# A change to a kernel

A Trainium2 kernel in Tile. Each change is traced through the code before it is run; then its result is given, and at the end why.

## The inputs

From the reference program:

~~~python
D_MODEL = 2048
BATCH = 1
SEQ = 1024
DEPTH = 1
ATT_HEAD_DIM = D_MODEL // 16
ATT_HEADS = 8
ATT_KV_HEADS = 2
ATT_WIDTH = ATT_HEADS * ATT_HEAD_DIM
ATT_KV_WIDTH = ATT_KV_HEADS * ATT_HEAD_DIM
WINDOW = 128
ATT_BLOCK = 128
ROPE_THETA = 10000.0
M_HEADS = 4
M_V_DIM = D_MODEL // 8
M_QK_DIM = M_V_DIM // 2
M_WIDTH = M_HEADS * M_V_DIM
M_QK_WIDTH = M_HEADS * M_QK_DIM
M_CHUNK = 64
MIX_WIDTH = ATT_WIDTH + M_WIDTH
IN_SIZES = (ATT_WIDTH, ATT_KV_WIDTH, ATT_KV_WIDTH, M_QK_WIDTH, M_QK_WIDTH, M_WIDTH, M_WIDTH, 4 * M_HEADS)
IN_WIDTH = ATT_WIDTH + 2 * ATT_KV_WIDTH + 2 * M_QK_WIDTH + 2 * M_WIDTH + 4 * M_HEADS
N_EXPERTS = 16
EXPERT_FF = D_MODEL // 2
CAPACITY_FACTOR = 2
EPS = 1e-6
kernel_name = "hymba_style_swa_mlstm_ec_moe_encoder"
_drawn_inputs = setup_inputs
def setup_inputs(seed: int = 0) -> dict:
    key = jax.random.key(seed)
    ks = jax.random.split(key, 16)
    f32 = jnp.float32
    nrm = lambda k, shape, scale: jax.random.normal(k, shape, f32) * scale
    f_bias = jnp.linspace(3.0, 6.0, M_HEADS, dtype=f32)
    gate_noise = nrm(ks[5], (DEPTH, 4, M_HEADS), 0.1)
    b_gates = gate_noise + jnp.stack([jnp.zeros((M_HEADS,), f32), jnp.zeros((M_HEADS,), f32), f_bias, f_bias])[None]
    return {
        "x": nrm(ks[0], (BATCH, SEQ, D_MODEL), 1.0),
        "c": nrm(ks[1], (BATCH, D_MODEL), 1.0),
        "w_ada": nrm(ks[2], (DEPTH, D_MODEL, 6 * D_MODEL), 0.5 * D_MODEL ** -0.5),
        "b_ada": nrm(ks[3], (DEPTH, 6 * D_MODEL), 0.01),
        "w_in": nrm(ks[4], (DEPTH, D_MODEL, IN_WIDTH), D_MODEL ** -0.5),
        "b_gates": b_gates,
        "q_gain": 1.0 + nrm(ks[6], (DEPTH, ATT_HEAD_DIM), 0.1),
        "k_gain": 1.0 + nrm(ks[7], (DEPTH, ATT_HEAD_DIM), 0.1),
        "sink": nrm(ks[8], (DEPTH, ATT_HEADS), 1.0),
        "m_gain": 1.0 + nrm(ks[9], (DEPTH, M_WIDTH), 0.1),
        "w_out": nrm(ks[10], (DEPTH, MIX_WIDTH, D_MODEL), MIX_WIDTH ** -0.5),
        "w_router": nrm(ks[11], (DEPTH, D_MODEL, N_EXPERTS), D_MODEL ** -0.5),
        "w_gate": nrm(ks[12], (DEPTH, N_EXPERTS, D_MODEL, EXPERT_FF), D_MODEL ** -0.5),
        "w_up": nrm(ks[13], (DEPTH, N_EXPERTS, D_MODEL, EXPERT_FF), D_MODEL ** -0.5),
        "w_down": nrm(ks[14], (DEPTH, N_EXPERTS, EXPERT_FF, D_MODEL), EXPERT_FF ** -0.5),
    }
def setup_inputs(seed=0):
    import zlib
    import numpy as np
    out = dict(_drawn_inputs(seed))
    spreads = {}
    factors = {'b_ada': 5.603, 'q_gain': 8.0, 'k_gain': 8.0, 'sink': 8.0, 'm_gain': 4.556}
    for name, (base, spread) in spreads.items():
        noise = np.random.default_rng([zlib.crc32(name.encode()), seed]).standard_normal(out[name].shape)
        drawn = base * np.exp(spread * noise) if base else spread * noise
        out[name] = __import__('jax').numpy.asarray(drawn.astype(out[name].dtype))
    for name, factor in factors.items():
        out[name] = (out[name] * factor).astype(out[name].dtype)
    return out
~~~

## The kernel

This version passes the check below. Parts that the changes do not touch are left out, as marked.

~~~python
import math
from contextlib import ExitStack, nullcontext
import numpy as np
import concourse.bass as bass
import concourse.tile as tile
from concourse import mybir
from concourse._compat import with_exitstack
F32 = mybir.dt.float32
F32R = mybir.dt.float32r
BF = mybir.dt.bfloat16
I32 = mybir.dt.int32
AF = mybir.ActivationFunctionType
OP = mybir.AluOpType
AX = mybir.AxisListType
PSUM = bass.MemoryType.PSUM
D = 2048
S = 1024
DH = 128
KT = D // 128
NT = S // 128
IN_W = 4624
AQ, AK, AV, MQ, MK, MV, MO, MG = 0, 1024, 1280, 1536, 2048, 2560, 3584, 4608
EPS = 1e-6
QSCALE = DH ** -0.5
BIG = 1e30
RING = 14
FIRST = [(i if i < 6 else i + 2, i) for i in range(8)] + [(10, 14), (11, 8), (12, 9), (13, 10), (14, 11),
                                                         (6, 15), (7, 16), (15, 12), (16, 13)]
RB = 1
XTB = 2
XTL = 2
XRB = 2
GROUPS = ((0, 4), (4, 6), (6, 8))
XL = 2
XB = ["acc", "acc", "t", "acc"]
PACE, PACEQ = 1.75, 0.5
YB = 5
NLO = 3
PACES = 1
XTN = 7
AEB = 3
PLAIN = tuple((cc, half) for cc in range(4) for half in range(2))
MIXED = ((0, 0), (2, 0), (0, 1), (2, 1), (1, 0), (3, 0), (1, 1), (3, 1))
DIRECT = ((0, 2), (0, 3))
FIRST_Q = (0, 2, 1, 3)
def _dram(nc, name, shape, dt=F32):
    return nc.dram_tensor(name, shape, dt, kind="Internal").ap()
def view(ap, offset, dims):
    return bass.AP(tensor=ap.tensor, offset=ap.offset + offset, ap=dims)
class Filler:
    def __init__(self):
        self.queue = []
    def add(self, gen):
        self.queue.append(gen)
    def step(self, n=1):
        while n and self.queue:
            try:
                next(self.queue[0])
                n -= 1
            except StopIteration:
                self.queue.pop(0)
    def drain(self):
        while self.queue:
            self.step()
@with_exitstack
def tile_kernel(ctx: ExitStack, tc: tile.TileContext, x, c, w_ada, b_ada, w_in, b_gates, q_gain, k_gain, sink,
# ... lines 67 to 72 left out
    qT_d = _dram(nc, "qT_d", (8, 128, S))
    kT_d = _dram(nc, "kT_d", (2, 128, S))
    v_d = _dram(nc, "v_d", (2, 128, NT, DH))
    mqT_d = _dram(nc, "mqT_d", (4, 128, S))
# ... lines 77 to 89 left out
    consts = ctx.enter_context(tc.tile_pool(name="consts", bufs=1))
    big = ctx.enter_context(tc.tile_pool(name="big", bufs=1))
    mc_cm = tc.tile_pool(name="mixconsts", bufs=1)
    mc = mc_cm.__enter__()
    wp_cm = tc.tile_pool(name="wp", bufs=3)
    wp = wp_cm.__enter__()
    psA = ctx.enter_context(tc.tile_pool(name="psA", bufs=4, space=PSUM))
    psB = ctx.enter_context(tc.tile_pool(name="psB", bufs=2, space=PSUM))
    def rsqrt(dst, src, tmp):
        nc.scalar.activation(tmp, src, AF.Ln)
        nc.scalar.activation(dst, tmp, AF.Exp, scale=-0.5)
        nc.vector.tensor_mul(tmp, dst, dst)
        nc.vector.tensor_mul(tmp, tmp, src)
        nc.vector.tensor_scalar(tmp, tmp, -0.5, 1.5, op0=OP.mult, op1=OP.add)
        nc.vector.tensor_mul(dst, dst, tmp)
    def bank(tag="s", pool=None, dt=F32):
        pool = pool or (psA if tag == "acc" else psB)
        return pool.tile([128, 512], dt, name=tag, tag=tag)
    ident = consts.tile([128, 128], F32, name="ident")
    nc.scalar.dma_start(ident, ident_in)
    ones = consts.tile([128, 128], F32, name="ones")
    nc.vector.memset(ones, 1.0)
    consts.tile([128, 32], F32, name="pad")
    cols = mc.tile([128, 108], F32, name="cols")
    b_col = cols[:, 0:96]
    sc1p = [mc.tile([128, 4], F32, name=f"sc1p{u}") for u in range(4)]
    sh1 = mc.tile([128, 16], F32, name="sh1")
    csil = mc.tile([128, 16], F32, name="csil")
    qg = mc.tile([128, 2], F32, name="qg")
    kg = mc.tile([128, 2], F32, name="kg")
    mean = mc.tile([128, 2], F32, name="mean")
# ... lines 121 to 123 left out
    gb = mc.tile([128, 1], F32, name="gb")
    nc.vector.memset(gb, 0.0)
    maskA = mc.tile([128, 384], F32, name="maskA", tag="maskA")
    sinkb = mc.tile([128, 8], F32, name="sinkb")
    mc.tile([128, 40], F32, name="pad")
    craw = mc.tile([128, 16], F32, name="craw")
    nc.gpsimd.dma_start(craw, view(c, 0, [[16, 128], [1, 16]]))
    ce = mc.tile([128, 16], F32, name="ce")
# ... lines 132 to 135 left out
    rows = mc.tile([108, 128], F32, name="rows")
# ... lines 137 to 144 left out
    nc.vector.tensor_scalar(qg, cols[:, 96:98], QSCALE, None, op0=OP.mult)
    nc.vector.tensor_copy(kg, cols[:, 98:100])
    ada_fill, att_fill = Filler(), Filler()
    nc.scalar.preload_act_table_set("natural_log_exp_and_others")
    mx_cm = tc.tile_pool(name="mx", bufs=1)
    mx = mx_cm.__enter__()
    hp = tc.tile_pool(name="hp", bufs=1)
    hpool = hp.__enter__()
    def quad(slot, dt=F32R):
        pool = hpool if slot > 4 else big if slot in (1, 2, 3) else mx
        return pool.tile([128, 4, S], dt, name=f"quad{slot}", tag=f"quad{slot}")
# ... lines 156 to 160 left out
    def ada_unit(pool, u, rows_at_once, eng, alu):
        acc = pool.tile([128, 512], F32, name="ada_acc", bufs=2 if pool is ae else 1)
        for j0 in range(0, 16, rows_at_once):
            t = pool.tile([128, rows_at_once, 512], F32, name="ada_w")
            eng.dma_start(t, view(w_ada, j0 * 6 * D + u * 512,
                                  [[16 * 6 * D, 128], [6 * D, rows_at_once], [1, 512]]))
            for j in range(rows_at_once):
                k = j0 + j
                if k == 0:
                    alu.tensor_scalar(acc, t[:, j], csil[:, 0:1], None, op0=OP.mult)
                else:
                    alu.scalar_tensor_tensor(acc, t[:, j], csil[:, k:k + 1], acc, op0=OP.mult, op1=OP.add)
            yield None
        yield acc
    def ada_col(pool, u, dst, bcol, plus, rows_at_once, eng, ps=None, alu=nc.vector):
        acc = None
        for acc in ada_unit(pool, u, rows_at_once, eng, alu):
            if acc is None:
                yield
        ps = bank("t") if ps is None else ps
        for b in range(4):
            nc.tensor.matmul(ps[:, b:b + 1], acc[:, b * 128:(b + 1) * 128], ones[:, 0:1], start=True, stop=True)
        nc.vector.scalar_tensor_tensor(dst, ps[:, 0:4], plus, bcol, op0=OP.add, op1=OP.add)
        yield
    def ada_row(pool, u, rows_at_once, eng):
        col = pool.tile([128, 4], F32, name="ada_c", bufs=2)
        yield from ada_col(pool, u, col, b_col[:, 4 * u:4 * u + 4], 0.0, rows_at_once, eng)
        ps = bank("t")
        nc.tensor.transpose(ps[0:4, 0:128], col, ident)
        row = pool.tile([4, 128], F32, name="ada_r", bufs=2)
        nc.vector.tensor_copy(row, ps[0:4, 0:128])
        eng.dma_start(view(mod_d, (u - 8) * 512, [[128, 4], [1, 128]]), row)
        yield
    ae_cm = tc.tile_pool(name="adae", bufs=AEB, side="right")
    ae = ae_cm.__enter__()
    ps_scale = bank("s")
    with tc.tile_pool(name="xp", bufs=1, side="right") as xp:
        epsc = xp.tile([128, 1], F32, name="epsc")
        nc.vector.memset(epsc, EPS)
        def x_scale(i):
            xt = []
            for q in range(2):
                xt.append(xp.tile([128, 1024], F32, name="xt", tag="xt", bufs=XTN))
                nc.sync.dma_start(xt[q], x[i * 128:(i + 1) * 128, q * 1024:(q + 1) * 1024])
            dg = xp.tile([128, 128], F32, name="dg", tag="dg", bufs=3)
            ss = xp.tile([128, 5], F32, name="ss", tag="ss", bufs=4)
            for q in range(2):
                sq = wp.tile([128, 1024], BF, name="ev", tag="ev", bufs=2)
                nc.scalar.activation(sq, xt[q], AF.Square, accum_out=ss[:, q:q + 1])
            nc.vector.tensor_scalar(ss[:, 4:5], ss[:, 0:1], ss[:, 1:2], 1.0 / D, op0=OP.add, op1=OP.mult)
            nc.scalar.activation(ss[:, 2:3], ss[:, 4:5], AF.Ln, bias=epsc)
            nc.vector.tensor_scalar(ss[:, 1:2], ss[:, 4:5], EPS, None, op0=OP.add)
            nc.scalar.activation(ss[:, 2:3], ss[:, 2:3], AF.Exp, scale=-0.5)
            nc.vector.tensor_scalar(ss[:, 3:4], ss[:, 2:3], ss[:, 2:3], ss[:, 1:2], op0=OP.mult, op1=OP.mult)
            nc.vector.tensor_scalar(ss[:, 3:4], ss[:, 3:4], -0.5, 1.5, op0=OP.mult, op1=OP.add)
            nc.vector.tensor_scalar(dg, ident, ss[:, 2:3], ss[:, 3:4], op0=OP.mult, op1=OP.mult)
            return xt, dg
        ahead = [x_scale(i) for i in range(XL)]
        for i in range(NT):
            if i + XL < NT:
                ahead.append(x_scale(i + XL))
            xt, dg = ahead[i]
            for q in range(4):
                ps = bank(XB[(4 * i + q) % len(XB)])
                for j in range(4):
                    k = 4 * q + j
                    nc.tensor.matmul(ps[:, j * 128:(j + 1) * 128], xt[q // 2][:, k % 8 * 128:(k % 8 + 1) * 128], dg, start=True, stop=True)
                p3 = ps.rearrange("p (j n) -> p j n", j=4)
                dst = hh4[q][:, :, i * 128:(i + 1) * 128]
                last_copy = nc.scalar.copy(dst, p3)
                nc.vector.tensor_sub(hl4[q][:, :, i * 128:(i + 1) * 128], p3, dst)
    ap_cm = tc.tile_pool(name="adap", bufs=2)
    ap = ap_cm.__enter__()
    bp_cm = tc.tile_pool(name="bias", bufs=1)
    bp = bp_cm.__enter__()
    gcol = mc.tile([128, 3, 64], F32, name="gcol")
    alb = mc.tile([128, 64], F32, name="alb")
    def gate_prep(pool):
        F, B = slice(0, 32), slice(32, 64)
        def t64(name, n=128, bufs=1):
            return pool.tile([64, n], F32, name=name, tag=name, bufs=bufs)
        gi, gf = t64("gi"), t64("gf")
        for dst, q in ((gi, 0), (gf, 2)):
            nc.sync.dma_start(dst, view(gate_d, 4 * q * S, [[128, 64], [1, 128]]))
        cur = t64("gs", bufs=2)
        nc.vector.tensor_scalar(cur, gf, 0.0, None, op0=OP.min)
        nc.scalar.activation(gf, gf, AF.Abs)
        nc.scalar.activation(gf, gf, AF.Exp, scale=-1.0)
        nc.vector.tensor_scalar(gf, gf, 1.0, None, op0=OP.add)
        nc.scalar.activation(gf, gf, AF.Ln)
        nc.vector.tensor_sub(cur, cur, gf)
        yield
        def scan(cur, op):
            s = 1
            while s < 128:
                nxt = t64("gs", bufs=2)
                nc.vector.tensor_tensor(nxt[F, s:], cur[F, s:], cur[F, :128 - s], op)
                nc.vector.tensor_copy(nxt[F, :s], cur[F, :s])
                nc.vector.tensor_tensor(nxt[B, :128 - s], cur[B, :128 - s], cur[B, s:], op)
                nc.vector.tensor_copy(nxt[B, 128 - s:], cur[B, 128 - s:])
                cur, s = nxt, 2 * s
            return cur
        cur = scan(cur, OP.add)
        b = t64("gb")
        nc.vector.tensor_copy(b, cur)
        yield
        a = t64("ga")
        nc.vector.tensor_sub(a, gi, b)
        M = scan(a, OP.max)
        red = t64("gr", 2)
        nc.vector.tensor_copy(red[F, 0:1], b[F, 127:128])
        nc.vector.tensor_copy(red[F, 1:2], M[F, 127:128])
        nc.vector.tensor_copy(red[B, 0:1], b[B, 0:1])
        nc.vector.tensor_copy(red[B, 1:2], M[B, 0:1])
        nc.sync.dma_start(view(red_d, 0, [[1, 64], [64, 2]]), red)
        rt = t64("grt", 16).rearrange("p (a c) -> p a c", a=2)
        for d in range(2):
            nc.sync.dma_start(rt[32 * d:32 * d + 4], view(red_d, 32 * d, [[8, 4], [64, 2], [1, 8]]))
        yield
        mp = t64("gmp", 9)
        nc.vector.memset(mp, 0.0)
        for i in range(8):
            nc.vector.scalar_tensor_tensor(mp[0:4, i + 1:i + 2], mp[0:4, i:i + 1], rt[0:4, 1, i:i + 1],
                                           rt[0:4, 0, i:i + 1], op0=OP.max, op1=OP.add)
            j = 7 - i
            nc.vector.scalar_tensor_tensor(mp[32:36, j:j + 1], mp[32:36, j + 1:j + 2], rt[32:36, 1, j:j + 1],
                                           rt[32:36, 0, j:j + 1], op0=OP.max, op1=OP.add)
        nc.sync.dma_start(view(mp_d, 0, [[8, 4], [1, 8]]), mp[0:4, 0:8])
        nc.sync.dma_start(view(mp_d, 32, [[8, 4], [1, 8]]), mp[32:36, 1:9])
        mcol = t64("gmc", 4)
        nc.sync.dma_start(mcol[:, 0:1], mp_d)
        yield
        nc.vector.tensor_scalar(M, M, mcol[:, 0:1], None, op0=OP.max)
        nc.sync.dma_start(M_d, M)
        nc.vector.tensor_max(mcol[:, 1:2], mcol[:, 0:1], red[:, 1:2])
        nc.vector.tensor_scalar(mcol[:, 2:3], mcol[:, 1:2], -1.0, None, op0=OP.mult)
        nc.scalar.activation(mcol[:, 3:4], mcol[:, 0:1], AF.Exp, bias=mcol[:, 2:3])
        nc.sync.dma_start(al_d, mcol[:, 3:4])
        e = t64("gf")
        nc.scalar.activation(e, M, AF.Exp, bias=mcol[:, 0:1], scale=-1.0)
        nc.sync.dma_start(e_d, e)
        nc.vector.tensor_add(b, b, M)
        nc.scalar.activation(b, b, AF.Exp, scale=-1.0)
        es = t64("gi")
        nc.scalar.activation(es, a, AF.Exp, bias=mcol[:, 2:3])
        nc.sync.dma_start(alb, view(al_d, 0, [[0, 128], [1, 64]]))
        yield
        ps = bank("t")
        for i, t in enumerate((a, b, es)):
            nc.tensor.transpose(ps[:, i * 64:(i + 1) * 64], t, ident[0:64, 0:64])
        nc.vector.tensor_copy(gcol.rearrange("p a b -> p (a b)"), ps[:, 0:192])
        yield
    def paired(t, x, put):
        return t.rearrange("p (x h d) -> p x h d" if put else "p (h x d) -> p x h d", x=2, h=2)[:, x]
    def split(raw, kt, width, scale, perm=False):
        n = raw.shape[1]
        hi = wp.tile([128, n, width], F32R, name="w_hi", tag="w_hi")
        lo = wp.tile([128, n, width], F32R, name="w_lo", tag="w_lo")
        if scale is None:
            nc.scalar.copy(hi, raw)
            nc.vector.tensor_sub(lo, raw, hi)
            return hi, lo
        for j in range(n):
            k = kt + j
            s = scale[k // 4][:, k % 4:k % 4 + 1]
            r, h, l = raw[:, j, :width], hi[:, j], lo[:, j]
            parts = [(r, h, l)]
            if perm:
                parts = [(paired(r, x, False), paired(h, x, True), paired(l, x, True)) for x in range(2)]
            for r, h, l in parts:
                nc.scalar.mul(h, r, s)
                nc.vector.scalar_tensor_tensor(l, r, s, h, op0=OP.mult, op1=OP.subtract)
        return hi, lo
    def bias_step(accv, raw, kt):
        for j in range(raw.shape[1]):
            s = sh1[:, kt + j:kt + j + 1]
            if kt + j == 0:
                nc.vector.tensor_scalar(accv, raw[:, j], s, None, op0=OP.mult)
            else:
                nc.vector.scalar_tensor_tensor(accv, raw[:, j], s, accv, op0=OP.mult, op1=OP.add)
    def load_w(pool, col0, width, kt, n, name, bufs=None):
        raw = pool.tile([128, n, width], F32, name=name, tag=name, bufs=bufs)
        nc.sync.dma_start(raw, view(w_in, kt * 128 * IN_W + col0, [[IN_W, 128], [128 * IN_W, n], [1, width]]))
        return raw
    def bias_cols(accv, nsub, perm=False):
        if perm:
            acc0, accv = accv, bp.tile([128, 256], F32, name="accq", tag="accq", bufs=1)
            for x in range(2):
                nc.scalar.copy(paired(accv, x, True), paired(acc0, x, False))
        ps = bank("t")
        for sub in range(nsub):
            nc.tensor.matmul(ps[:, sub:sub + 1], accv[:, sub * 128:(sub + 1) * 128], ones[:, 0:1],
                             start=True, stop=True)
        col = mc.tile([128, 2], F32, name="bcol", tag="bcol", bufs=4)
        nc.scalar.copy(col[:, 0:nsub], ps[:, 0:nsub])
        return col
    def mm3(ps, ah, al, bh, bl, start, stop):
        nc.tensor.matmul(ps, ah, bh, start=start, stop=False)
        nc.tensor.matmul(ps, ah, bl, start=False, stop=False)
        return nc.tensor.matmul(ps, al, bh, start=False, stop=stop)
    def accv_tile(width):
        t = bp.tile([128, 512], F32, name="accv", tag="accv", bufs=2)
        return t[:, 0:width]
    def block_T(col0, evac, shifted=True, before=None, pace=PACE, perm=False):
        nsub = 2
        accs = [[bank("acc") for _ in range(2)] for _ in range(nsub)]
        accv = accv_tile(nsub * 128) if shifted else None
        col = None
        for kk in range(8):
            kt = 2 * kk
            if before:
                before(kk)
            raw = load_w(wp, col0, 256, kt, 2, "w_raw", bufs=4)
            if shifted:
                bias_step(accv, raw, kt)
                if kk == 7:
                    col = bias_cols(accv, nsub, perm)
            hi, lo = split(raw, kt, nsub * 128, sc1p, perm)
            for sub in range(nsub):
                for half in range(2):
                    for j in range(2):
                        cs = slice(sub * 128, (sub + 1) * 128)
                        ts = slice(half * 512, (half + 1) * 512)
                        mm3(accs[sub][half], hi[:, j, cs], lo[:, j, cs], hh[kk][:, j, ts], hl[kk][:, j, ts],
                            kt + j == 0, kt + j == KT - 1)
            ada_fill.step(int((kk + 1) * pace) - int(kk * pace))
            att_fill.step(1 + kk % 2)
        for half in range(2):
            for sub in range(nsub):
                evac(sub, half, accs[sub][half], col[:, sub:sub + 1] if shifted else None)
    def ev_tile():
        return wp.tile([128, 512], F32, name="ev", tag="ev", bufs=2)
    def block_N(col0, dst):
        accv = accv_tile(512)
        brow = bp.tile([128, 512], F32, name="brow", tag="brow", bufs=1)
        for th in range(2):
            accs = [bank("acc") for _ in range(4)]
            for kt in range(KT):
                raw = load_w(wp, col0, 512, kt, 1, "w_raw", bufs=4)
                hi, lo = split(raw, kt, 512, sc1p)
                if th == 0:
                    bias_step(accv, raw, kt)
                    if kt == KT - 1:
                        ps = bank("t")
                        nc.tensor.matmul(ps, ones, accv, start=True, stop=True)
                        nc.scalar.copy(brow, ps)
                for tt in range(4):
# ... lines 408 to 410 left out
                if kt % 2:
                    ada_fill.step(1 + (kt % 8 == 3))
                    att_fill.step(1 + (kt % 4 == 3))
            for tt in range(4):
                o = ev_tile()
# ... lines 416 to 418 left out
    def keep(base):
        def evac(sub, half, ps, col):
            o = ev_tile()
            nc.scalar.copy(o, ps)
            nc.scalar.dma_start(raw_d[base + 2 * sub + half], o)
        return evac
    def scale_unit(kk):
        if kk % 2 == 0:
            u = kk // 2
            for _ in ada_col(ae, 4 + u, sc1p[u], b_col[:, 16 + 4 * u:20 + 4 * u], 1.0, 2, nc.sync, ps_scale[:, 4 * u:4 * u + 4]):
                pass
    block_T(AK, keep(0), shifted=False, before=scale_unit, perm=True)
    for u in range(4):
        ada_fill.add(ada_col(ae, u, sh1[:, 4 * u:4 * u + 4], b_col[:, 4 * u:4 * u + 4], 0.0, 2, nc.sync))
    block_T(AV, keep(4), shifted=False, pace=3)
    with tc.tile_pool(name="early", bufs=1, side="right") as ep:
        graw = ep.tile([128, KT, 16], F32, name="graw")
        nc.scalar.dma_start(graw, view(w_in, MG, [[IN_W, 128], [128 * IN_W, KT], [1, 16]]))
        zero = ep.tile([128, 128], F32, name="zero")
        nc.gpsimd.memset(zero, 0.0)
        gw = ep.tile([128, KT, 128], F32R, name="gw")
# ... lines 440 to 458 left out
    def with_shift(col0, width, base, evac, perm=False):
        nsub = max(width // 128, 1)
        accv = accv_tile(width)
        for kk in range(8):
            t = ap.tile([128, 2, 512], F32, name="ada_w")
            raw = t[:, :, 0:width]
            nc.sync.dma_start(raw, view(w_in, kk * 256 * IN_W + col0, [[IN_W, 128], [128 * IN_W, 2], [1, width]]))
            bias_step(accv, raw, 2 * kk)
            if kk % 2:
                yield
        if width < 128:
            acc16, accv = accv, bp.tile([128, 128], F32, name="accp", tag="accp", bufs=1)
            nc.vector.memset(accv, 0.0)
            for g in range(4):
                nc.vector.tensor_copy(accv[:, 32 * g:32 * g + 4], acc16[:, 4 * g:4 * g + 4])
        col = bias_cols(accv, nsub, perm)
        if width < 128:
            nc.vector.tensor_add(col[:, 0:1], col[:, 0:1], gb)
        yield
        for half in range(2):
            for sub in range(nsub):
                t = ev_tile()
                nc.sync.dma_start(t, raw_d[base + 2 * sub + half])
                if width < 128:
                    t2 = ev_tile()
                    nc.sync.dma_start(t2[0:112], raw_d[base + half, 16:128])
                    nc.vector.tensor_add(t[0:112], t[0:112], t2[0:112])
                evac(sub, half, t, col[:, sub:sub + 1])
                yield
    rope = {}
    def head_evac(gain, base):
        ys, y2s = {}, {}
        def evac(sub, half, ps, col):
            rp = rope["pool"]
            y = ys[sub, half] = rp.tile([128, 512], F32, name="y", tag="y", bufs=YB)
            nc.scalar.activation(y, ps, AF.Identity, bias=col)
            y2 = y2s[sub] = ev_tile()
            nc.scalar.activation(y2, y, AF.Square)
            if sub == 0:
                return
            if half == 0:
                y2s["ps"] = bank("s")
            pss = y2s["ps"]
            for i in range(4):
                for x in range(2):
                    nc.tensor.matmul(pss[:, 8 * half + 2 * i:8 * half + 2 * i + 2], y2s[x][:, i * 128:(i + 1) * 128], mean,
                                     start=x == 0, stop=x == 1)
            if half == 0:
                return
            cs, sn = rope["cos"], rope["sin"]
            r = rp.tile([128, 3, 16], F32, name="r", tag="r", bufs=2)
            nc.vector.tensor_scalar(r[:, 0], pss[:, 0:16], EPS, None, op0=OP.add)
            rsqrt(r[:, 1], r[:, 0], r[:, 2])
            for half in range(2):
                ts = slice(half * 512, (half + 1) * 512)
                rb = rp.tile([128, 8, 64], F32, name="rb", tag="rb", bufs=RB)
                nc.scalar.copy(rb, r[:, 1, 8 * half:8 * half + 8, None].to_broadcast([128, 8, 64]))
                pr = bank("s")
                for b in range(4):
                    nc.tensor.transpose(pr[:, b * 128:(b + 1) * 128],
                                        rb[:, 2 * b:2 * b + 2].rearrange("p h d -> p (h d)"), ident)
                y = [ys[x, half] for x in range(2)]
                for x in range(2):
                    nc.vector.scalar_tensor_tensor(y[x], y[x], gain[:, x:x + 1], pr, op0=OP.mult, op1=OP.mult)
                for x in range(2):
                    a = rp.tile([128, 512], F32, name="a", tag="a", bufs=2)
                    b = rp.tile([128, 512], F32, name="b", tag="b", bufs=2)
                    nc.gpsimd.tensor_mul(a, y[x], cs[:, ts])
                    nc.vector.tensor_mul(b, y[1 - x], sn[:, ts])
                    (nc.gpsimd.tensor_add if x else nc.gpsimd.tensor_sub)(a, a, b)
                    for h in range(2):
                        nc.sync.dma_start(base(h)[64 * x:64 * x + 64, ts], a[64 * h:64 * h + 64])
        return evac
    def gate_evac(sub, half, ps, col):
        nc.scalar.activation(ps, ps, AF.Identity, bias=col)
        for q in range(4):
            nc.sync.dma_start(gate_d[4 * q:4 * q + 4, half * 512:(half + 1) * 512], ps[32 * q:32 * q + 4])
    def v_evac(sub, half, ps, col):
        rp = rope["pool"]
        nc.scalar.activation(ps, ps, AF.Identity, bias=col)
        pv = bank("s")
        for b in range(4):
            nc.tensor.transpose(pv[:, b * 128:(b + 1) * 128], ps[:, b * 128:(b + 1) * 128], ident)
        o = rp.tile([128, 512], F32, name="a", tag="a", bufs=2)
        nc.vector.tensor_copy(o, pv)
        nc.sync.dma_start(v_d[sub, :, half * 4:half * 4 + 4, :], o)
    for u in range(8, 24):
        ada_fill.add(ada_row(ap, u, 2, nc.sync))
    with tc.tile_pool(name="rope", bufs=1, side="right") as rp:
        with tc.issue_after(last_copy.ins):
            for g in range(4):
                nc.scalar.dma_start(gb[32 * g:32 * g + 4], view(b_gates, 4 * g, [[1, 4], [1, 1]]))
            nc.scalar.dma_start(maskA, near)
            nc.scalar.dma_start(sinkb, view(sink, 0, [[0, 128], [1, 8]]))
        cosS = rp.tile([128, S], F32, name="cosS")
        nc.scalar.dma_start(cosS, cosT)
        sinS = rp.tile([128, S], F32, name="sinS")
        nc.scalar.dma_start(sinS, sinT)
        rope.update(pool=rp, cos=cosS, sin=sinS)
        att_fill.add(with_shift(MG, 16, 8, gate_evac))
        att_fill.add(gate_prep(rp))
        att_fill.add(with_shift(AV, 256, 4, v_evac))
        att_fill.add(with_shift(AK, 256, 0, head_evac(kg, lambda h: kT_d[h]), True))
        for b in range(4):
            block_T(AQ + 256 * b, head_evac(qg, lambda h, b=b: qT_d[2 * b + h]), perm=True, pace=PACEQ)
        att_fill.drain()
    at_cm = tc.tile_pool(name="att", bufs=2, side="right")
    at = at_cm.__enter__()
    def attention():
        for g in range(2):
            kT = at.tile([128, S], F32, name="kT", tag="kT", bufs=1)
            nc.sync.dma_start(kT, kT_d[g])
            vS = at.tile([128, NT, DH], F32, name="vS", tag="vS", bufs=1)
            nc.sync.dma_start(vS, v_d[g])
            for n in range(NT):
                lo, hi = max(n - 1, 0), min(n + 2, NT)
                nk = (hi - lo) * 128
                m0 = (lo - (n - 1)) * 128
                q = at.tile([128, 4, 128], F32, name="q", tag="q")
                nc.sync.dma_start(q, view(qT_d, 4 * g * 128 * S + n * 128, [[S, 128], [128 * S, 4], [1, 128]]))
                yield
                st = at.tile([128, 5, 4], F32, name="st", tag="st")
                P = []
                for h in range(4):
                    ps = bank("s")
                    nc.tensor.matmul(ps[:, 0:nk], q[:, h], kT[:, lo * 128:hi * 128], start=True, stop=True)
                    p = at.tile([128, 384], F32, name="P", tag="P", bufs=4)
                    nc.vector.tensor_tensor_reduce(p[:, 0:nk], ps[:, 0:nk], maskA[:, m0:m0 + nk], 1.0,
                                                   sinkb[:, 4 * g + h:4 * g + h + 1], op0=OP.add, op1=OP.max,
                                                   accum_out=st[:, 0, h:h + 1])
                    P.append(p)
                    if h % 2:
                        hs = slice(h - 1, h + 1)
                        nc.vector.tensor_scalar(st[:, 1, hs], st[:, 0, hs], -1.0, None, op0=OP.mult)
                        nc.vector.tensor_sub(st[:, 2, hs], sinkb[:, 4 * g + h - 1:4 * g + h + 1], st[:, 0, hs])
                        nc.scalar.activation(st[:, 2, hs], st[:, 2, hs], AF.Exp)
                        for e in (h - 1, h):
                            nc.scalar.activation(P[e][:, 0:nk], P[e][:, 0:nk], AF.Exp, bias=st[:, 1, e:e + 1],
                                                 accum_out=st[:, 3, e:e + 1])
                        nc.vector.tensor_add(st[:, 3, hs], st[:, 3, hs], st[:, 2, hs])
                        nc.vector.reciprocal(st[:, 4, hs], st[:, 3, hs])
                        for e in (h - 1, h):
                            nc.scalar.mul(P[e][:, 0:nk], P[e][:, 0:nk], st[:, 4, e:e + 1])
                        yield
                PT = []
                for b in range(hi - lo):
                    pp = bank("t")
                    for h in range(4):
                        nc.tensor.transpose(pp[:, h * 128:(h + 1) * 128], P[h][:, b * 128:(b + 1) * 128], ident)
                    t = at.tile([128, 512], F32, name="PT", tag="PT", bufs=3)
                    if b == 1:
                        nc.vector.tensor_copy(t, pp)
                    else:
                        nc.scalar.copy(t, pp)
                    PT.append(t)
                    yield
                po = bank("t")
                for b in range(hi - lo):
                    nc.tensor.matmul(po, vS[:, lo + b], PT[b], start=b == 0, stop=b == hi - lo - 1)
                o = at.tile([128, 4, 128], F32, name="ao", tag="ao", bufs=1)
                nc.scalar.copy(o.rearrange("p h t -> p (h t)"), po)
                nc.sync.dma_start(view(mix_d, 4 * g * 128 * S + n * 128, [[S, 128], [128 * S, 4], [1, 128]]), o)
                yield
    for b in range(2):
        def mk_evac(sub, half, ps, col, b=b):
            o = ev_tile()
            nc.scalar.activation(o, ps, AF.Identity, bias=col)
            nc.scalar.dma_start(mkT_d[2 * b + sub, :, half * 512:(half + 1) * 512], o)
        def mq_evac(sub, half, ps, col, b=b):
            o = ev_tile()
            nc.vector.tensor_scalar(o, ps, col, QSCALE, op0=OP.add, op1=OP.mult)
            nc.scalar.dma_start(mqT_d[2 * b + sub, :, half * 512:(half + 1) * 512], o)
        block_T(MK + 256 * b, mk_evac)
        if b == 0:
            att_fill.add(attention())
        block_T(MQ + 256 * b, mq_evac)
    for b in range(2):
        block_N(MV + 512 * b, lambda t, b=b: mv_d[t * 128:(t + 1) * 128, b * 512:(b + 1) * 512])
    last_sigmoid = [None]
    for b in range(4):
        def mo_evac(sub, half, ps, col, b=b):
            o = ev_tile()
            last_sigmoid[0] = nc.scalar.activation(o, ps, AF.Sigmoid, bias=col)
            nc.scalar.dma_start(smo_d[2 * b + sub, :, half * 512:(half + 1) * 512], o)
        block_T(MO + 256 * b, mo_evac)
    att_fill.drain()
    ada_fill.drain()
    with tc.issue_after(last_sigmoid[0].ins):
# ... lines 647 to 654 left out
    def mix_tile(k, raw=None):
        if raw is None:
            raw = work[:, 2 + k % 2]
            nc.sync.dma_start(raw, mix_d[k])
        for i in range(2):
            h, l = (t[:, k % 8] for t in parts4[i])
            r = raw[:, i * 512:(i + 1) * 512]
            nc.scalar.copy(h, r)
            nc.vector.tensor_sub(l, r, h)
        return [[t[:, k % 8] for t in p] for p in parts4]
    raw_load = [None]
    def out_block(tg, nb, mixes, k0, accs=None, tts=range(4)):
# ... lines 667 to 670 left out
        for k in range(8):
            raw = wp.tile([128, 1, 512], F32, name="w_raw", tag="w_raw", bufs=4)
# ... lines 673 to 684 left out
    def mlstm(ml):
        msk = ml.tile([128, 2, 128], F32, name="msk", tag="msk", bufs=1)
        nc.sync.dma_start(msk, after)
        for h in range(4):
            qT = ml.tile([128, S], F32, name="mqT", tag="mqT")
            nc.sync.dma_start(qT, mqT_d[h])
            kT = ml.tile([128, S], F32, name="mkT", tag="mkT")
            nc.sync.dma_start(kT, mkT_d[h])
            V = ml.tile([128, NT, 257], F32, name="mV", tag="mV")
            nc.sync.dma_start(V[:, :, 0:256], view(mv_d, h * 256, [[1024, 128], [128 * 1024, NT], [1, 256]]))
            nc.gpsimd.memset(V[:, :, 256:257], 1.0)
            E = ml.tile([128, 2, S], F32, name="mE", tag="mE", bufs=1)
            nc.sync.dma_start(E, view(M_d, h * S, [[0, 128], [4 * S, 2], [1, S]]))
            qe = ml.tile([128, 2, S], F32, name="mqe", tag="mqe", bufs=1)
            nc.sync.dma_start(qe, view(e_d, h * S, [[0, 128], [4 * S, 2], [1, S]]))
            smo = ml.tile([128, 2, S], F32, name="msm", tag="msm")
            nc.sync.dma_start(smo, view(smo_d, 2 * h * 128 * S, [[S, 128], [128 * S, 2], [1, S]]))
            ke = ml.tile([128, 2, S], F32, name="mke", tag="mke")
            C = ml.tile([128, 2, NT, 257], F32, name="mC", tag="mC")
            hs = ml.tile([128, NT, 256], F32, name="mh", tag="mh")
            st = ml.tile([128, 8, NT], F32, name="mst", tag="mst", bufs=2)
# ... lines 706 to 730 left out
            for i in range(NT - 1):
                for d in range(2):
# ... lines 733 to 735 left out
                    pu = bank("s" if d else "t")
                    nc.tensor.matmul(pu[:, 0:257], ke[:, d, c * 128:(c + 1) * 128], V[:, c], start=True, stop=True)
                    if i == 0:
                        nc.vector.tensor_copy(C[:, d, n], pu[:, 0:257])
# ... lines 740 to 743 left out
            for g in range(2):
                hf = slice(g * 512, (g + 1) * 512)
                pq = bank("s")
                for i in range(4):
                    cs = slice((4 * g + i) * 128, (4 * g + i + 1) * 128)
                    nc.tensor.matmul(pq[:, i * 128:(i + 1) * 128], kT[:, cs], qT[:, cs], start=True, stop=True)
                for d in range(2):
                    nc.vector.tensor_mul(E[:, d, hf], E[:, d, hf], pq)
                yield
            for c in range(NT):
                cs = slice(c * 128, (c + 1) * 128)
                pn = []
                for d in range(2):
                    p = bank("s" if d else "t")
                    inter = c > 0 if d == 0 else c < NT - 1
                    nc.tensor.matmul(p[:, 0:257], E[:, d, cs], V[:, c], start=True, stop=not inter)
                    if inter:
                        nc.tensor.matmul(p[:, 0:257], qe[:, d, cs], C[:, d, c], start=False, stop=True)
                    pn.append(p)
                    nc.vector.tensor_copy(st[:, d, c:c + 1], p[:, 256:257])
# ... lines 764 to 768 left out
                t1 = ml.tile([128, 256], F32, name="mt1", tag="mt1", bufs=2)
# ... lines 770 to 796 left out
    with tc.tile_pool(name="ml", bufs=1, side="right") as ml:
# ... lines 798 to 815 left out
    rt = ctx.enter_context(tc.tile_pool(name="route", bufs=1, side="right"))
    ew = ctx.enter_context(tc.tile_pool(name="ew", bufs=8, side="right"))
    chunks, left, extra = {}, [], []
    def order(e, w):
        return MIXED if e + w == 0 else PLAIN
# ... lines 821 to 827 left out
    def load_next(eng=nc.sync):
# ... lines 829 to 831 left out
        n, slot = FIRST[n] if n < len(FIRST) else (n, (n - len(FIRST)) % RING)
# ... lines 833 to 837 left out
        if slot < 8:
            raw = ew.tile([128, 2, 1024], F32, name="ew", tag="ew")
# ... lines 840 to 845 left out
    o3_cm = tc.tile_pool(name="o3", bufs=2, side="right")
    o3 = o3_cm.__enter__()
    rw = mc.tile([128, 384], F32, name="maskA", tag="maskA")
# ... lines 849 to 851 left out
    ridx = o3.tile([32, 1], I32, name="ridx", bufs=1)
# ... lines 853 to 857 left out
    mcols = o3.tile([128, 32], F32, name="mcols", bufs=1)
    nc.vector.tensor_copy(mcols, pt[:, 0:32])
    pr = rt.tile([128, KT, 16], F32, name="hits", tag="hits", bufs=2)
    nc.vector.tensor_mul(pr, wr, mcols[:, 0:16, None].to_broadcast([128, KT, 16]))
    prs = o3.tile([128, 16], F32, name="prs", bufs=1)
    nc.vector.tensor_reduce(prs, pr.rearrange("p k e -> p e k"), axis=AX.X, op=OP.add)
    pt = bank("t")
    nc.tensor.matmul(pt[:, 0:16], ones, prs, start=True, stop=True)
    lbias = o3.tile([128, 16], F32, name="lbias", bufs=1)
    nc.vector.tensor_copy(lbias, pt[:, 0:16])
    nc.vector.tensor_scalar(mcols[:, 16:32], mcols[:, 16:32], 1.0, None, op0=OP.add)
    nc.vector.tensor_mul(wr, wr, mcols[:, 16:32, None].to_broadcast([128, KT, 16]))
    wr2 = o3.tile([128, KT, 32], F32R, name="wr2", bufs=1)
    nc.scalar.copy(wr2[:, :, 0:16], wr)
    nc.vector.tensor_sub(wr2[:, :, 16:32], wr, wr2[:, :, 0:16])
    fold = o3.tile([32, 16], F32, name="fold", bufs=1)
    nc.vector.tensor_add(fold, ident[0:32, 0:16], ident[0:32, 16:32])
    lgT = o3.tile([32, 4, 128], F32, name="lgT", bufs=1)
    sh2x = rt.tile([128, 16], F32, name="sh2x")
    sc2x = rt.tile([128, 16], F32, name="sc2x")
# ... lines 878 to 880 left out
    def borrowed(pool, name):
        t = pool.tile([128, D], F32, name=name, tag=name)
        extra.append(t.rearrange("p (a b) -> p a b", a=2))
    borrowed(rt, "g2b")
    ssq = o3.tile([128, NT, 4], F32, name="ssq", bufs=1)
    rs = rt.tile([128, 4, NT], F32, name="rs")
    aff = rt.tile([128, NT, 16], F32, name="aff")
    place = rt.tile([128, NT, 2], BF, name="place")
    info = rt.tile([128, NT, 16, 6], BF, name="info")
    rem = o3.tile([128, 4, 16], F32, name="rem", bufs=1)
    rrem = o3.tile([128, 4], F32, name="rrem", bufs=1)
    rpart = o3.tile([128, 4, 3], BF, name="rpart", bufs=1)
    iot = rt.tile([128, 128], F32, name="iot")
    nc.gpsimd.iota(iot, pattern=[[1, 128]], base=0, channel_multiplier=0, allow_small_or_imprecise_dtypes=True)
    pcol = o3.tile([128, 1], F32, name="pcol", bufs=1)
    nc.gpsimd.iota(pcol, pattern=[[0, 1]], base=0, channel_multiplier=1, allow_small_or_imprecise_dtypes=True)
    for i in range(NT):
        nc.gpsimd.memset(place[:, i, 0:1], float(128 * i))
        nc.gpsimd.tensor_copy(place[:, i, 1:2], pcol)
    before = rt.tile([128, 128], BF, name="before")
    nc.gpsimd.memset(before, 1.0)
    nc.gpsimd.affine_select(before, before, pattern=[[-1, 128]], compare_op=OP.is_gt, fill=0.0, base=0,
                            channel_multiplier=1)
    r_fill = Filler()
    def affinities(g):
# ... lines 906 to 910 left out
        L = aff[:, gs]
        ps = bank("t")
        for i in range(n):
            nc.tensor.matmul(ps[:, i * 16:(i + 1) * 16], lgT[:, (gs.start + i) % 4], fold, start=True, stop=True)
        nc.vector.tensor_mul(L, ps[:, 0:n * 16].rearrange("p (t e) -> p t e", e=16),
                             rs[:, 2, gs, None].to_broadcast([128, n, 16]))
# ... lines 917 to 936 left out
    def spread(e, t0, t1):
        ps = bank("s")
        for i in range(t0, t1):
            nc.tensor.transpose(ps[:, (i - t0) * 128:(i - t0 + 1) * 128], aff[:, i, e:e + 1].to_broadcast([128, 128]),
                                ident)
        return ps
    def count(cnt, e, i, row, own, t0, t1, c):
        a = aff[:, i, e:e + 1]
        def add(part, op, c):
            hits = rt.tile([128, 512], BF, name="hits", bufs=2)
            nc.vector.tensor_scalar(hits[:, part], row[:, part], a, 0.0, op0=op, op1=OP.add,
                                    accum_out=cnt[:, i, c:c + 1])
# ... lines 949 to 955 left out
        hits = rt.tile([128, 512], BF, name="hits", bufs=2)
        nc.vector.scalar_tensor_tensor(hits[:, 0:128], row[:, k:k + 128], a, before, op0=OP.is_equal, op1=OP.mult,
                                       accum_out=cnt[:, i, 2:3])
    def rank(cnt, e, groups, g):
        t0, t1 = groups[g]
        for h in range(g + 1):
            row = spread(e, *groups[h])
            for i in range(0 if h == g else t0, t1):
                own = groups[h][0] <= i < groups[h][1]
                count(cnt, e, i, row, own, *groups[h], 3 + (h if i >= groups[h][1] else h - 1))
                yield
    cnt = rt.tile([128, NT, 5], F32, name="cnt")
    nc.gpsimd.memset(cnt, 0.0)
    def run(gen):
        for _ in gen:
            pass
    split_x = [None]
    def residual(t, nb, xr):
# ... lines 974 to 976 left out
        xh = o3.tile([128, 512], F32R, name="xTh", bufs=XTB)
        xl = o3.tile([128, 512], F32R, name="xTl", bufs=XTL)
        split_x[0] = nc.scalar.copy(xh, ps)
        nc.vector.tensor_sub(xl, ps, xh)
        sq = rt.tile([128, 512], BF, name="hits", bufs=2)
# ... lines 982 to 993 left out
    for tg, nb, tts in [(tg, nb, range(4)) for tg in range(2) for nb in range(4)][:-1] + [(1, 3, (0, 1)), (1, 3, (2, 3))]:
# ... lines 995 to 998 left out
        for k, accs in enumerate(out_block(tg, nb, mixes, 8, held if first_block else None, tts)):
# ... lines 1000 to 1003 left out
            if 4 <= k < 4 + len(tts):
# ... lines 1005 to 1008 left out
                else:
                    xr = o3.tile([128, 512], F32, name="xr", bufs=XRB)
# ... lines 1011 to 1014 left out
        for xr, acc in zip(pre, accs):
# ... lines 1016 to 1050 left out
    tp = ctx.enter_context(tc.tile_pool(name="top", bufs=1, side="right"))
    tri = tp.tile([128, 128], BF, name="tri")
    nc.gpsimd.memset(tri, 1.0)
    nc.gpsimd.affine_select(tri, tri, pattern=[[1, 128]], compare_op=OP.is_ge, fill=0.0, base=0, channel_multiplier=-1)
    onb = tp.tile([128, 128], BF, name="onb")
    nc.gpsimd.memset(onb, 1.0)
    slot = tp.tile([128, NT, 16], F32, name="slot")
    left.append(quad(2, F32))
    mo_p = ctx.enter_context(tc.tile_pool(name="moe", bufs=1))
    borrowed(mo_p, "y")
    borrowed(mo_p, "hT")
    mo_p.tile([128, 24], F32, name="pad")
# ... lines 1063 to 1067 left out
    def select(tp):
        flip = tp.tile([128, 128], F32, name="flip")
# ... lines 1070 to 1072 left out
        buf = tp.tile([64, 256], F32, name="affT")
        best = tp.tile([64, 128], F32, name="best")
# ... lines 1075 to 1088 left out
        while n > 16:
# ... lines 1090 to 1092 left out
            bT = tp.tile([128, 32], F32, name="bT")
            nc.scalar.copy(bT[:, 0:n], pt[:, n:2 * n])
            pr = bank("s")
            nc.tensor.matmul(pr[0:n, 0:128], bT[:, 0:n], flip, start=True, stop=True)
            top = tp.tile([32, 128], F32, name="top", bufs=2)
            chain.append(nc.vector.tensor_max(top[0:n], best[0:n], pr[0:n, 0:128]))
            yield
            d = 64
            while n == 32 and d:
                a, nxt = top, tp.tile([32, 128], F32, name="top", bufs=2)
# ... lines 1103 to 1108 left out
        least = tp.tile([16, 1], F32, name="least")
# ... lines 1110 to 1113 left out
        ge = tp.tile([128, NT + 1, 2, 16], BF, name="ge")
# ... lines 1115 to 1119 left out
        ppv = pp[:, 0:256].rearrange("p (i a e) -> p i a e", a=2, e=16)
        nc.tensor.matmul(pp[:, 0:288], tri, ge.rearrange("p i a e -> p (i a e)"), start=True, stop=False)
        for j in range(NT):
            if j + 1 < NT:
# ... lines 1124 to 1127 left out
        rk = tp.tile([128, NT, 2, 16], F32, name="rk")
# ... lines 1129 to 1132 left out
    def prep(e, p):
        oh = mo_p.tile([128, NT, 128], BF, name="oh")
# ... lines 1135 to 1143 left out
        mt = mo_p.tile([128, 12], F32, name="mt", bufs=3)
        idx = mo_p.tile([128, 1], I32, name="idx", bufs=3)
        xg = mo_p.tile([128, D], F32, name="xg")
        def gather(to, rows, at):
            return nc.gpsimd.indirect_dma_start(out=to, out_offset=None, in_=rows,
                                                in_offset=bass.IndirectOffsetOnAxis(ap=at[:, :1], axis=0))
# ... lines 1150 to 1153 left out
        else:
            for q in FIRST_Q:
                at = mo_p.tile([128, 1], I32, name=f"idx{q}")
# ... lines 1157 to 1172 left out
    def tokens_T(p, after=None, first=False):
        p["xh"], p["xl"], p["tmp"] = {}, {}, {}
        for q in FIRST_Q if first else range(4):
            xh = mo_p.tile([128, 4, 128], F32R, name=f"xh{q}")
            xl = mo_p.tile([128, 4, 128], F32R, name=f"xl{q}")
            ps = bank("t")
            tmp = mo_p.tile([128, 512], F32, name="xtmp", bufs=2)
# ... lines 1180 to 1197 left out
    def chunk(e, w, cc, half, direct=False):
# ... lines 1199 to 1202 left out
        for j in range(2):
# ... lines 1204 to 1206 left out
            hi = mo_p.tile([128, 1024], F32R, name="ehi", bufs=4)
            lo = mo_p.tile([128, 1024], F32R, name="elo", bufs=NLO)
# ... lines 1209 to 1221 left out
        acc, (first, last) = p["acc"][w], (order(e, w)[0], order(e, w)[-1])
# ... lines 1223 to 1233 left out
    def gated(p):
        yt = p["y"] = mo_p.tile([128, D], F32, name="y", tag="y")
        for q in range(2):
            nc.scalar.activation(yt[:, q * 512:(q + 1) * 512], p["acc"][0][q], AF.Silu)
    def hidden(p):
        yt, p["hid"] = p["y"], []
        for q in range(2):
            hid = yt[:, 1024 + q * 512:1024 + (q + 1) * 512]
            nc.vector.tensor_mul(hid.rearrange("t (j p) -> t p j", j=4),
                                 p["acc"][1][q].rearrange("t (p j) -> t p j", j=4),
                                 yt[:, q * 512:(q + 1) * 512].rearrange("t (p j) -> t p j", j=4))
            p["hid"].append(hid)
    def hidden_T(p):
        p["hh"], p["hl"] = [], []
        hT = mo_p.tile([128, 2, 2, 4, 128], F32R, name="hT", tag="hT")
# ... lines 1249 to 1259 left out
    def down(e, p, side):
        y = p["y"]
        if not g2b:
            g2b.append(rt.tile([128, D], F32, name="g2b", tag="g2b"))
# ... lines 1264 to 1283 left out
    first.drain()
    first.add(tokens_T(P[0], first=True))
    first.drain()
    run(select(tp))
# ... lines 1288 to 1332 left out
_INS = ["x", "c", "w_ada", "b_ada", "w_in", "b_gates", "q_gain", "k_gain", "sink", "m_gain", "w_out", "w_router",
# ... lines 1334 to 1343 left out
    after = np.stack([np.where(t >= s, 0.0, BIG), np.where(t <= s, 0.0, BIG)], 1).astype(f)
# ... lines 1345 to 1348 left out
def bind(nc, inputs):
    arrays, args = {}, []
    given = [(n, np.ascontiguousarray(inputs[n])) for n in _INS] + list(_constants().items())
    for name, a in given:
        a = np.ascontiguousarray(a)
        arrays[f"in_{name}_dram"] = a
        args.append(nc.dram_tensor(f"in_{name}_dram", a.shape, mybir.dt.from_np(a.dtype), kind="ExternalInput").ap())
    args.append(nc.dram_tensor("out_0_dram", (1, S, D), F32, kind="ExternalOutput").ap())
    return arrays, args
def kernel(**inputs):
    import concourse.bacc as _bacc
    from concourse.bass_utils import run_bass_kernel_spmd as _run
    nc = _bacc.Bacc("TRN2", target_bir_lowering=False, num_devices=1)
    arrays, args = bind(nc, inputs)
    with tile.TileContext(nc, schedule_with_timeline_sim=True) as tc:
        tile_kernel(tc, *args)
    r = _run(nc, [arrays], core_ids=[0])
    return r.results[0]["out_0_dram"]
~~~

## The check

Each version is built for the chip and then run in the instruction-level simulator with its race detector on. The run must end, and the outputs must be finite and agree with the reference within bounds. A version can fail by a data race, a semaphore race, a deadlock, NaN or inf, wrong values, a read of memory that it has not written, or a refusal by the build. The simulator fills memory that was never written with NaN and refuses most reads of bytes that still belong to an earlier tile. Tile gives a tile its slot at its first write; tiles of one tag take their slots in the order in which the code first writes them, while other ready work may be reordered; a deadlock over slots is found when the kernel is built. The race detector takes semaphore waits and drains, with what follows from them, as order. Queue order serves between TensorE's matmuls and transposes, except in the row-tile case below; on another engine it does not order a compute instruction's write after an earlier compute instruction's read, whatever the distance. It also counts as data races, when nothing orders them, two engines on one PSUM bank and 32-partition quadrant, reads included; two matmuls from different row tiles of one tiling mode into one bank and quadrant; and two Pool instructions in which different Q7 cores both read or both write the same 16 partitions, the cores being counted from each operand's start partition. A wait on an engine's compute instruction covers its earlier compute instructions. Most reads of SBUF or PSUM bytes last written under another tensor's name are refused, padding included.

## Change 1, to the kernel above

~~~diff
--- before.py
+++ after.py
@@ -242,6 +242,7 @@
         gi, gf = t64("gi"), t64("gf")
         for dst, q in ((gi, 0), (gf, 2)):
             nc.sync.dma_start(dst, view(gate_d, 4 * q * S, [[128, 64], [1, 128]]))
+        yield
         cur = t64("gs", bufs=2)
         nc.vector.tensor_scalar(cur, gf, 0.0, None, op0=OP.min)
         nc.scalar.activation(gf, gf, AF.Abs)
@@ -276,7 +277,8 @@
         rt = t64("grt", 16).rearrange("p (a c) -> p a c", a=2)
         for d in range(2):
             nc.sync.dma_start(rt[32 * d:32 * d + 4], view(red_d, 32 * d, [[8, 4], [64, 2], [1, 8]]))
-        yield
+        for _ in range(3):
+            yield
         mp = t64("gmp", 9)
         nc.vector.memset(mp, 0.0)
         for i in range(8):
@@ -289,7 +291,8 @@
         nc.sync.dma_start(view(mp_d, 32, [[8, 4], [1, 8]]), mp[32:36, 1:9])
         mcol = t64("gmc", 4)
         nc.sync.dma_start(mcol[:, 0:1], mp_d)
-        yield
+        for _ in range(3):
+            yield
         nc.vector.tensor_scalar(M, M, mcol[:, 0:1], None, op0=OP.max)
         nc.sync.dma_start(M_d, M)
         nc.vector.tensor_max(mcol[:, 1:2], mcol[:, 0:1], red[:, 1:2])
@@ -304,7 +307,8 @@
         es = t64("gi")
         nc.scalar.activation(es, a, AF.Exp, bias=mcol[:, 2:3])
         nc.sync.dma_start(alb, view(al_d, 0, [[0, 128], [1, 64]]))
-        yield
+        for _ in range(3):
+            yield
         ps = bank("t")
         for i, t in enumerate((a, b, es)):
             nc.tensor.transpose(ps[:, i * 64:(i + 1) * 64], t, ident[0:64, 0:64])
@@ -555,10 +559,10 @@
         sinS = rp.tile([128, S], F32, name="sinS")
         nc.scalar.dma_start(sinS, sinT)
         rope.update(pool=rp, cos=cosS, sin=sinS)
+        att_fill.add(with_shift(AV, 256, 4, v_evac))
+        att_fill.add(with_shift(AK, 256, 0, head_evac(kg, lambda h: kT_d[h]), True))
         att_fill.add(with_shift(MG, 16, 8, gate_evac))
         att_fill.add(gate_prep(rp))
-        att_fill.add(with_shift(AV, 256, 4, v_evac))
-        att_fill.add(with_shift(AK, 256, 0, head_evac(kg, lambda h: kT_d[h]), True))
         for b in range(4):
             block_T(AQ + 256 * b, head_evac(qg, lambda h, b=b: qT_d[2 * b + h]), perm=True, pace=PACEQ)
         att_fill.drain()
~~~

### Trace

1. The hunks, in order.
 - gate_prep: a `yield` after the gi/gf loads from `gate_d`.
 - Three yields replace one after the `red_d` → `rt` loads.
 - The same after the `mp_d` → `mcol` load.
 - The same after the `al_d` → `alb` load, before the `bank("t")` transposes.
 - The queue order becomes AV, AK, MG, gate_prep instead of MG, gate_prep, AV, AK. Shared tags are accv, ada_w, ev, bcol, y, a, b, r, rb, accq and banks s and t.
 No shape, operand or address changes.

2. Counting steps. `att_fill.step(1 + kk % 2)` gives 1,2,1,2,1,2,1,2 = 12 per block_T, so 48 over the four AQ blocks, with block ends after 12, 24, 36 and 48. A 256-wide with_shift yields 4 (odd kk) + 1 + 4 = 9 times; MG yields 4 + 1 + 2 = 7. gate_prep yielded 6 and now yields 1+1+1+3+3+3+1 = 13. `StopIteration` does not spend n.
 Old: MG 1-7, gate 8-13, AV 14-22, AK 23-31.
 New: AV 1-9, AK 10-18, MG 19-25, gate 26-38. All end before 48, and `att_fill.drain()` closes the rest anyway.

3. Does an AK evacuation straddle a block end? The y tiles of the first three calls live until the fourth, and `bufs=YB` is 5. A block end writes four more, so a straddle would need up to seven slots and deadlock. AK loads are steps 10-13, the column 14, evacs 15, 16, 17, 18. Block 0 ends after 12, while AK is still loading and holds no y. Block 1 has kk0: 13; kk1: 14, 15; kk2: 16; kk3: 17, 18. All four evacs fall before block 1's own evac. Closed by the count.

4. ev has 2 slots. AK sub 0 holds y2 across a yield; the next trip writes t, `activation(y, ps, ...)` releases t, then y2 takes its slot. Peak is 2. Between steps 15 and 18 block_T runs only load, bias, split and matmuls, and the ada filler takes no ev. The bank in `y2s["ps"]` is held from step 16 to 18; one s bank remains for pr, and nothing else takes s in that span. Closed.

5. AV evacs are steps 6-9, inside block 0. Each takes one ev, one s bank and one "a" tile and retains none across its yield.

6. accv, bufs=2. AV holds one over steps 1-5 beside block 0's. AK's is first written at step 10 (kk6) and lives to step 14; block 0's ends at kk7 before block 1's is written at kk0. Peak 2. MG's is written at 19 (kk4 of block 1) and ends at 23 (kk7), beside block 1's. Peak 2. accq has one slot: AK uses it at step 14 and block 1 at kk7, each within one bias_cols call. accp is MG's alone.

7. MG straddles block 1's end: half 0 is step 24, half 1 is step 25 in block 2. What is held? Only col, tag bcol with bufs=4, beside block 1's col: two live. t and t2 are released by the DMAs of `gate_evac`, which come before the yield, so block 1's evac finds both ev slots in time. t2 rows 0:112 are written and only those are read.

8. Are sources written before their reads? sh1 was already needed by the first with_shift at the same point. cosS, sinS, gb and kg are written before the queue is filled. `raw_d` slots 0-7 come from keep(0) and keep(4); the MG slots are written in lines left out that precede the fillers and do not change. `gate_d` is written at 24 and 25 and read at 26, the right program order, which Tile turns into waits.

9. Longer gaps in gate_prep. M (gs), a, b, red, mcol and mp stay live across yields. The last gs tile is M; no new gs tile follows. `t64("gf")` and `t64("gi")` reuse tags whose old tiles were last read before. No other code in the rope pool uses g* tags. The block 2 end at 36 falls in gate_prep, where of the rope pool's tags head_evac touches y, r, rb, a, b only. The t bank is taken after the yields, at step 38, and read by the gcol copy before the final yield. The ada fillers keep no t bank across a yield.

10. Consumers: gcol, alb, M_d and e_d serve the later mLSTM part (partly left out); kT_d and v_d serve attention. All are written by the drain inside the rope block, before those readers. Footprints per tag are unchanged, so space is unchanged.

11. Weighing: the riskiest change is the moved AK evacuation against five y slots and two ev slots; steps 15-18 lie wholly within block 1, as `att_fill.step(1 + kk % 2)` fixes. MG's straddle holds only a bcol slot. Data flow and arithmetic are the same. The forecast is a pass.

Verdict before the run: it passes the check (chance of passing: 94 in 100).

### Result

The version passed the check.

## Why change 1 passed

A near version deadlocked:

~~~text
DeadlockException: Deadlock detected!
Tile maskA_11457 (needed by I-11458, InstDMACopy from kernel.py::854) is waiting for a slot of tag 'maskA' (without tag= or offset=, a tile's tag is its name) of pool 'mixconsts' (bufs=1); all of that tag's slots are held by maskA_93.
Tile quad0_8886 (needed by I-8894, InstDMACopy from kernel.py::672) is waiting for a slot of tag 'quad0' (without tag= or offset=, a tile's tag is its name) of pool 'mx' (bufs=1); all of that tag's slots are held by quad0_120.
[cut]
~~~

From that version to this one:

~~~diff
--- before.py
+++ after.py
@@ -560,8 +560,8 @@
         nc.scalar.dma_start(sinS, sinT)
         rope.update(pool=rp, cos=cosS, sin=sinS)
+        att_fill.add(with_shift(AV, 256, 4, v_evac))
+        att_fill.add(with_shift(AK, 256, 0, head_evac(kg, lambda h: kT_d[h]), True))
         att_fill.add(with_shift(MG, 16, 8, gate_evac))
         att_fill.add(gate_prep(rp))
-        att_fill.add(with_shift(AV, 256, 4, v_evac))
-        att_fill.add(with_shift(AK, 256, 0, head_evac(kg, lambda h: kT_d[h]), True))
         for b in range(4):
             block_T(AQ + 256 * b, head_evac(qg, lambda h, b=b: qT_d[2 * b + h]), perm=True, pace=PACEQ)
~~~

The fragile place is AK's `head_evac`. It keeps `ys[sub, half]` until its fourth call, while each AQ block end makes four such calls itself, and tag y has `bufs=YB`, five slots.

`att_fill.step(1 + kk % 2)` gives 12 steps per block, so block ends follow steps 12, 24, 36 and 48. With AV and AK queued first, AK loads in steps 10-13, forms its column in 14 and makes its four evacuations in 15-18, inside block 1. MG and the 13-step `gate_prep` come later and hold no y.

The near version queues MG 1-7, `gate_prep` 8-20, AV 21-29, AK 30-38. AK's evacuations are 35-38, and block 2 ends after 36. AK then holds two y tiles, and the block's fourth would be a sixth. AK's two tiles wait for AK's later calls, whose y tiles are first written after it in code order; the block's three wait for this fourth call itself. Two `y2s["ps"]` banks are held as well.

The visible message names only maskA and quad0. These are likely later waiters behind the stall, since the y line is not visible. The slot-order rule comes from the check; the counts come from the code.

On a chip. No chip run of this version is shown, and a pass in the simulator leaves that open.

The trace in hindsight. Step 3 decided it: AK's evacuations at 15-18 against block ends at 12 and 24, with five y slots. Its "up to seven slots" recounts as three held plus four new. Step 4 also closed the s banks, and steps 6 and 7 recount correctly for accv and MG's straddle.

Step 9 is false in one item: "mcol and mp stay live across yields". The last readers of mp are the two DMAs to `mp_d`, issued before the next yield; with no later gmp tile this has no effect. Step 7 also errs in one item: t2 is last read by the `tensor_add` in with_shift, not by the DMAs of `gate_evac`, which read only t; both come before the yield, so its conclusion stands.

Step 8 rested on left-out lines for MG's `raw_d` slots, and step 10 partly on mlstm's. The result settles both doubts for this check. The trace did not work out the old order with the longer `gate_prep`, which is the near version's failure.

To carry over. When yields are added or generators reordered in a step-driven filler, recount at which step each multi-call evacuation runs, and check whether a block end that uses the same tags falls between its calls, adding the held tiles and banks to those the block needs.
